# A change to a kernel

A Trainium2 kernel in Tile for eight cores. Each change is traced through the code before it is run; then its result is given, and at the end why.

## The inputs

From the reference program:

~~~python
D_MODEL = 1024
BATCH = 1
SEQ = 256
DEPTH = 2
HEAD_DIM = 64
HEADS_PER_GROUP = D_MODEL // (2 * HEAD_DIM)
ATTN_GROUPS = ((128, 1), (512, 4), (2048, 16))
N_GROUPS = len(ATTN_GROUPS)
N_ATTN_HEADS = N_GROUPS * HEADS_PER_GROUP
GROUP_WIDTH = HEADS_PER_GROUP * HEAD_DIM
ATTN_OUT = GROUP_WIDTH
BLOCK = 128
REL_BUCKETS = 32
REL_MAX_DIST = 2048
NEG = -1e30
SSM_WIDTH = D_MODEL // 2
SSM_GROUP = 16
SSM_GROUPS = SSM_WIDTH // SSM_GROUP
SSM_STATE = 64
DT_MIN = 1e-3
DT_MAX = 1e-1
D_FF = 2816
QKV_COLS = 3 * N_GROUPS * GROUP_WIDTH
IN_COLS = QKV_COLS + SSM_WIDTH + 2 * D_MODEL
N_MOD = 9
EPS = 1e-6
kernel_name = "hybrid_dilated_attn_s5_macaron_adaln"
~~~

The reference program's inputs, by name, type and shape, before any split over the cores:

~~~text
x: bfloat16 [1, 256, 1024]
c: bfloat16 [1, 1024]
w_ada: bfloat16 [2, 1024, 9216]
b_ada: bfloat16 [2, 9216]
norm_ffn1: bfloat16 [2, 1024]
w_ffn1_in: bfloat16 [2, 1024, 5632]
w_ffn1_out: bfloat16 [2, 2816, 1024]
norm_mix: bfloat16 [2, 1024]
w_in: bfloat16 [2, 1024, 7168]
rel_bias: bfloat16 [32, 24]
lam_re: bfloat16 [2, 32, 64]
lam_im: bfloat16 [2, 32, 64]
log_dt: bfloat16 [2, 32]
b_re: bfloat16 [2, 32, 64, 16]
b_im: bfloat16 [2, 32, 64, 16]
c_re: bfloat16 [2, 32, 16, 64]
c_im: bfloat16 [2, 32, 16, 64]
d_skip: bfloat16 [2, 32, 16]
w_glu: bfloat16 [2, 512, 2048]
w_attn_proj: bfloat16 [2, 512, 1024]
w_out: bfloat16 [2, 1024, 1024]
norm_ffn2: bfloat16 [2, 1024]
w_ffn2_in: bfloat16 [2, 1024, 5632]
w_ffn2_out: bfloat16 [2, 2816, 1024]
final_norm: bfloat16 [1024]
~~~

## The kernel

This version passes the check below. Parts that the changes do not touch are left out, as marked.

~~~python
import ml_dtypes
import numpy as np
import concourse.tile as tile
from concourse import bass, mybir
AF = mybir.ActivationFunctionType
ALU = mybir.AluOpType
AX = mybir.AxisListType
BF = mybir.dt.bfloat16
F16 = mybir.dt.float16
F32 = mybir.dt.float32
I32 = mybir.dt.int32
P = 128
HC = 130
D = 1024
DEPTH = 2
FF = 352
EPS = 1e-6
NEG = -1e30
GROUPS = ((128, 1), (512, 4), (2048, 16))
W8 = ("core_a", "core_b", "hbm")
TWO_PI = 6.283185
MAGIC = 12582912.0
# ... lines 23 to 43 left out
def _t5_bucket(dist):
    max_exact = 16
    d = np.maximum(dist, max_exact).astype(np.float32)
    large = max_exact + (np.log(d / max_exact) / np.log(2048 / max_exact) * (32 - max_exact)).astype(np.int32)
    large = np.minimum(large, 31)
    return np.where(dist < max_exact, dist, large).astype(np.int32)
def _bias_consts():
    onehot = np.zeros((32, 2, 7, 64), np.float32)
    mask = np.full((3, 2, 7, 64), NEG, np.float32)
    for off in range(2):
        for di in range(7):
            for n in range(63):
# ... lines 56 to 59 left out
                for g, (window, dil) in enumerate(GROUPS):
                    if d % dil == 0 and d // dil <= window // dil:
                        mask[g, off, di, n] = 0.0
    full = np.concatenate([onehot, mask], 0).transpose(0, 2, 1, 3) if False else np.concatenate([onehot, mask], 0)
    return full.reshape(35, 896).astype(ml_dtypes.bfloat16)
def kernel(tc, ins, outs):
    nc = tc.nc
    out = outs[0]
    pid = nc.sync.partition_id()
    gpid = nc.gpsimd.partition_id()
    V, S, G, T = nc.vector, nc.scalar, nc.gpsimd, nc.tensor
    groups8 = [list(range(8))]
# ... lines 72 to 79 left out
    with tc.sbuf_pool(name="wts", bufs=1) as wp, \
         tc.sbuf_pool(name="cst", bufs=1) as cp, \
         tc.sbuf_pool(name="exch", bufs=1) as ep, \
         tc.sbuf_pool(name="ada", bufs=5) as ap_, \
# ... lines 84 to 87 left out
         tc.tile_pool(name="dram", bufs=1, space=bass.MemoryType.DRAM) as dp:
        def mm(name, shape=(P, 512), dt=F32):
            return pm.tile(list(shape), dt, name=name, tag="mm")
        def sm(name, shape=(P, P), dt=F32):
            return psm.tile(list(shape), dt, name=name, tag="sm")
        def work(name, shape, dt=F32, bufs=None):
            return kp.tile(list(shape), dt, name=name, tag=name) if bufs is None else kp.tile(list(shape), dt, name=name, tag=name, bufs=bufs)
        order_cm = tc.manual_schedule()
        order_cm.__enter__()
        prep_cm = tc.sbuf_pool(name="prep", bufs=1)
        tp = prep_cm.__enter__()
        crow = cp.tile([P, 1], BF, name="crow")
        nc.scalar.dma_start(out=crow[:], in_=ins["c"][:, :].rearrange("o p -> p o"))
        pack = cp.tile([P, 321], BF, name="pack")
        nc.scalar.dma_start(out=pack[:], in_=c_pack[:, :])
        xin = cp.tile([P, 2, P], BF, name="xin")
        nc.scalar.dma_start(out=xin[:], in_=ins["x"][0].rearrange("(h t) d -> t h d", h=2))
        identb, flipb, iot = pack[:, 0:128], pack[:, 128:256], pack[:, 256:321]
        identf = cp.tile([P, P], F32, name="identf")
        identh = cp.tile([P, P], F16, name="identh")
        onesf = cp.tile([P, P], F32, name="onesf")
        V.memset(onesf[:], 1.0)
        V.tensor_copy(identf[:], identb)
        V.tensor_copy(identh[:], identb)
        badarows = cp.tile([18, P], BF, name="badarows")
        nc.sync.dma_start(
            out=badarows[:],
            in_=ins["b_ada"].rearrange("l (m e p) -> (l m) e p", m=9, e=8)[:, bass.ds(pid, 1), :].rearrange("m e p -> m (e p)"),
        )
        normrows = cp.tile([6, P], BF, name="normrows")
        for i, nm in enumerate(("norm_ffn1", "norm_mix", "norm_ffn2")):
            nc.gpsimd.dma_start(out=normrows[2 * i:2 * i + 2, :], in_=ins[nm][:, :])
        rbsel = cp.tile([35, 3], BF, name="rbsel")
        V.tensor_copy(rbsel[32:35, :], identb[32:35, 32:35])
        nc.gpsimd.dma_start(
            out=rbsel[0:32, :],
            in_=ins["rel_bias"].rearrange("b (g h) -> b g h", h=8)[:, :, bass.ds(gpid, 1)].rearrange("b g h -> b (g h)"),
        )
        oh = tp.tile([35, 896], BF, name="oh")
        nc.gpsimd.dma_start(out=oh[:], in_=c_onehot[:, :])
        lamrows = tp.tile([8, P], BF, name="lamrows")
        nc.gpsimd.dma_start(out=lamrows[0:4, :], in_=ins["lam_re"].rearrange("l (q g) p -> (l q) (g p)", g=2))
        nc.gpsimd.dma_start(out=lamrows[4:8, :], in_=ins["lam_im"].rearrange("l (q g) p -> (l q) (g p)", g=2))
        ldt = tp.tile([4, 2, 1], BF, name="ldt")
        nc.gpsimd.dma_start(out=ldt[:], in_=ins["log_dt"].rearrange("l (q g) -> (l q) g", g=2).unsqueeze(2))
        dsk = tp.tile([4, 1, 32], BF, name="dsk")
        nc.gpsimd.dma_start(out=dsk[:], in_=ins["d_skip"].rearrange("l (q g) c -> (l q) (g c)", g=2).unsqueeze(1))
        bin_ = tp.tile([P, 2, 4, 16], BF, name="bin")
        for ri, nm in enumerate(("b_re", "b_im")):
            nc.gpsimd.dma_start(out=bin_[:, ri], in_=ins[nm].rearrange("l (q g) p c -> (g p) (l q) c", g=2))
        craw = tp.tile([P, 2, 64], BF, name="craw")
        for ri, nm in enumerate(("c_re", "c_im")):
            nc.gpsimd.dma_start(out=craw[:, ri], in_=ins[nm].rearrange("l g c p -> (l g c) p"))
        sgn = cp.tile([P, 1], F32, name="sgn")
        cactf = cp.tile([P, 1], F32, name="cactf")
        cact = cp.tile([P, 2], BF, name="cact")
        S.activation(sgn[:], crow[:], AF.Tanh, scale=0.5)
        V.tensor_scalar(sgn[:], sgn[:], 0.5, 0.5, op0=ALU.mult, op1=ALU.add)
        V.tensor_tensor(cactf[:], sgn[:], crow[:], op=ALU.mult)
        V.tensor_copy(cact[:, 0:1], cactf[:])
        V.tensor_tensor(cact[:, 1:2], cactf[:], cact[:, 0:1], op=ALU.subtract)
        modown = [cp.tile([P, 9], F32, name=f"modown{l}") for l in range(2)]
        bada = cp.tile([P, 18], F32, name="bada")
        normv = cp.tile([P, 6], F32, name="normv")
        def tr_rows(dst, src, n, name):
            pt = sm(name, (P, n), BF)
            T.transpose(pt[:, :n], src, identb[0:n, 0:n])
            V.tensor_copy(dst, pt[:, :n])
        tr_rows(bada[:], badarows[:], 18, "tr_b")
        tr_rows(normv[:], normrows[:], 6, "tr_n")
        def ada_load(l, m):
            wt = ap_.tile([P, D], BF, name="adaw", tag="adaw")
            for q in range(2):
                nc.sync.dma_start(out=wt[:, q * 512:(q + 1) * 512], in_=ins["w_ada"][l, :, m * D + q * 512:m * D + (q + 1) * 512])
            return wt
        class Ada:
            def __init__(self, l, m0, m1):
                self.l, self.m0, self.m1 = l, m0, m1
                n = m1 - m0
                self.send = ep.tile([P, n, 8], F32, name=f"adas{l}_{m0}")
                self.recv = ep.tile([P, 8, n], F32, name=f"adar{l}_{m0}")
                self.w = {}
            def load(self, ms):
                for m in ms:
                    self.w[m] = ada_load(self.l, m)
            def mul(self, ms):
                for m in ms:
                    ps = sm("adap", (P, 8, 2))
                    for e in range(8):
                        T.matmul(ps[:, e, :], self.w[m][:, e * P:(e + 1) * P], cact[:], start=True, stop=True)
                    V.reduce_sum(self.send[:, m - self.m0, :], ps[:], axis=AX.X)
            def trigger(self, cc):
                s = next_sem(cc)
                inc = cc.remote_dma_broadcast_einops(self.recv[:], self.send[:], remote_sem=s, rearrange="R p m S -> S p R m")
                cc.wait_inc(s, inc, acquire=[self.recv[:]])
            def finish(self):
                l, m0, m1 = self.l, self.m0, self.m1
                V.reduce_sum(modown[l][:, m0:m1], self.recv[:].rearrange("p r m -> p m r"), axis=AX.X)
                V.tensor_tensor(modown[l][:, m0:m1], modown[l][:, m0:m1], bada[:, l * 9 + m0:l * 9 + m1], op=ALU.add)
                for i in range(m0 // 3, m1 // 3):
                    make_mod(l, i)
        def load_ffn_in(l, i):
            t = wp.tile([P, 8, 2, FF], BF, name=f"w1_{l}_{i}", tag="w1", bufs=3)
            w = ins["w_ffn1_in" if i == 0 else "w_ffn2_in"]
            for k in range(8):
                nc.sync.dma_start(
                    out=t[:, k, :, :],
                    in_=w[l, k * P:(k + 1) * P, :].rearrange("p (t c) -> p t c", t=2)[:, :, bass.ds(pid * FF, FF)],
                )
            return t
        def load_ffn_out(l, i):
            t = wp.tile([P, 3, D], BF, name=f"w2_{l}_{i}", tag="w2", bufs=3)
            w = ins["w_ffn1_out" if i == 0 else "w_ffn2_out"]
            for k in range(3):
                n = min(P, FF - k * P)
                for q in range(2):
                    nc.sync.dma_start(out=t[0:n, k, q * 512:(q + 1) * 512], in_=w[l, k * P:k * P + n, q * 512:(q + 1) * 512])
            return t
        def load_mix(l):
            w = ins["w_in"]
            wqkv = wp.tile([P, 8, 3, 3, 64], BF, name=f"wqkv{l}")
            srcq = w[l, :, 0:4608].rearrange("(k p) (i g h e) -> p k i g h e", p=P, i=3, g=3, h=8)
            for i in range(3):
                for g in range(3):
                    nc.sync.dma_start(
                        out=wqkv[:, :, g, i, :],
                        in_=srcq[:, :, i, g, bass.ds(pid, 1), :].rearrange("p k h e -> p k (h e)"),
                    )
            wu = wp.tile([P, 8, 64], BF, name=f"wu{l}")
            srcu = w[l, :, 4608:5120].rearrange("(k p) c -> p k c", p=P)
            nc.sync.dma_start(out=wu[:], in_=srcu[:, :, bass.ds(pid * 64, 64)])
            wg = wp.tile([P, 8, 2, P], BF, name=f"wg{l}")
            srcg = w[l, :, 5120:7168].rearrange("(k p) (t c) -> p k t c", p=P, t=2)
            for t in range(2):
                for k in range(0, 8, 4):
                    nc.sync.dma_start(out=wg[:, k:k + 4, t, :], in_=srcg[:, k:k + 4, t, bass.ds(pid * P, P)])
            woy = wp.tile([P, 8, 2, P], BF, name=f"woy{l}")
            nc.sync.dma_start(out=woy[0:64, :, 0, :], in_=ins["w_attn_proj"][l].rearrange("(r p) c -> p r c", p=64))
            gl = ins["w_glu"][l].rearrange("(r p) (t c) -> p r t c", p=64, t=2)
            for t in range(2):
                nc.sync.dma_start(out=woy[64:128, :, t, :], in_=gl[:, :, t, bass.ds(pid * P, P)])
            wo = wp.tile([P, 8, P], BF, name=f"wo{l}")
            srco = ins["w_out"][l].rearrange("(r p) c -> p r c", p=P)
            for r in range(0, 8, 4):
                nc.sync.dma_start(out=wo[:, r:r + 4, :], in_=srco[:, r:r + 4, :])
            return dict(qkv=wqkv, u=wu, g=wg, oy=woy, o=wo)
        xT = cp.tile([P, 2, P], F32, name="xT")
        for hf in range(2):
# ... lines 236 to 238 left out
        def ebuf(name, shape, dt=BF):
            return ep.tile(list(shape), dt, name=name)
        bufs = {}
        for l in range(DEPTH):
            for hf in range(2):
                for i in range(3):
                    bufs["st", l, i, hf] = ebuf(f"st{l}{i}{hf}", (P, 8), F32)
                    if l == 0:
                        bufs["h", l, i, hf] = ebuf(f"h{l}{i}{hf}", (P, 8, HC), F16)
                    elif i < 2:
                        bufs["h", l, i, hf] = bufs["h", 0, i, hf]
                for key, nm in ((("pr", l, 0, hf), "pr0"), (("pr", l, 1, hf), "pr1"), (("oy", l, hf), "oy"), (("mg", l, hf), "mg")):
                    if l == 1 and nm != "pr1":
                        bufs[key] = bufs[(key[0], 0) + key[2:]]
                    elif l == 0:
                        bufs[key] = ebuf(f"{nm}{l}{hf}", (P, 8, P), F16 if nm[:2] == "pr" else BF)
        for hf in range(2):
            bufs["fin", hf] = bufs["pr", 1, 0, hf]
        modc = [[None] * 3 for _ in range(2)]
        ssm = {}
        bias = {}
        def make_mod(l, i):
            t = cp.tile([P, 2], F32, name=f"modc{l}{i}")
            V.scalar_tensor_tensor(t[:, 0:1], modown[l][:, 3 * i + 1:3 * i + 2], 1.0, normv[:, 2 * i + l:2 * i + l + 1], op0=ALU.add, op1=ALU.mult)
            V.tensor_scalar(t[:, 1:2], modown[l][:, 3 * i + 2:3 * i + 3], 0.5 if i == 1 else 0.25, None, op0=ALU.mult)
            modc[l][i] = t
        def rsqrt(ssum, n, name):
            w = work("rs_" + name, (P, 6))
            V.tensor_scalar(w[:, 0:1], ssum, 1.0 / n, EPS, op0=ALU.mult, op1=ALU.add)
            V.tensor_scalar(w[:, 1:2], ssum, -0.5 / n, -0.5 * EPS, op0=ALU.mult, op1=ALU.add)
            V.tensor_scalar(w[:, 2:3].bitcast(I32), w[:, 0:1].bitcast(I32), -0.5, 1597463007.0, op0=ALU.mult, op1=ALU.add)
            y = w[:, 2:3]
            for it in range(2):
                V.scalar_tensor_tensor(w[:, 3:4], y, w[:, 1:2], y, op0=ALU.mult, op1=ALU.mult)
                V.scalar_tensor_tensor(w[:, 4 + it:5 + it], w[:, 3:4], 1.5, y, op0=ALU.add, op1=ALU.mult)
                y = w[:, 4 + it:5 + it]
            return y
        def ssm_prep():
            ldtb = tp.tile([4, 2, 64], BF, name="ldtb")
            V.tensor_copy(ldtb[:], ldt[:].to_broadcast([4, 2, 64]))
            dskb = tp.tile([4, 4, 32], BF, name="dskb")
            V.tensor_copy(dskb[:], dsk[:].to_broadcast([4, 4, 32]))
            lam = tp.tile([P, 8], F32, name="lam")
            ldtc = tp.tile([P, 4], F32, name="ldtc")
            dcol = tp.tile([P, 4], F32, name="dcol")
            tr_rows(lam[:], lamrows[:], 8, "tr_lam")
            tr_rows(ldtc[:], ldtb[:].rearrange("a g p -> a (g p)"), 4, "tr_ldt")
            tr_rows(dcol[:], dskb[:].rearrange("a j c -> a (j c)"), 4, "tr_d")
            lre, lim = lam[:, 0:4], lam[:, 4:8]
            dt = tp.tile([P, 4], F32, name="dt")
            S.activation(dt[:], ldtc[:], AF.Exp)
            lr = tp.tile([P, 4], F32, name="lr")
            V.tensor_tensor(lr[:], lre, dt[:], op=ALU.mult)
            f1 = tp.tile([P, 4], F32, name="f1")
            V.tensor_tensor(f1[:], lim, dt[:], op=ALU.mult)
            V.tensor_scalar(f1[:], f1[:], 1.0 / (2 * np.pi), None, op0=ALU.mult)
            def frac(dst, src, tmp):
                V.tensor_scalar(tmp, src, MAGIC, -MAGIC, op0=ALU.add, op1=ALU.add)
                V.tensor_tensor(dst, src, tmp, op=ALU.subtract)
            tmp4 = tp.tile([P, 4], F32, name="tmp4")
            frac(f1[:], f1[:], tmp4[:])
            ph = tp.tile([P, 4, 4, 2], F32, name="ph")
            pht = tp.tile([P, 4, 4, 2], F32, name="pht")
            mag = tp.tile([P, 4, 4], F32, name="mag")
            for m in range(4):
                V.tensor_scalar(ph[:, m, :, 0], f1[:], float(m + 1), 0.25, op0=ALU.mult, op1=ALU.add)
                V.tensor_scalar(ph[:, m, :, 1], f1[:], float(m + 1), None, op0=ALU.mult)
                S.activation(mag[:, m, :], lr[:], AF.Exp, scale=float(m + 1))
            frac(ph[:], ph[:], pht[:])
            tph = tp.tile([P, 2, 4, 65], F32, name="tph")
            tpt = tp.tile([P, 2, 4, 65], F32, name="tpt")
            f4 = tp.tile([P, 4], F32, name="f4")
            V.tensor_scalar(f4[:], f1[:], 4.0, None, op0=ALU.mult)
# ... lines 312 to 314 left out
            frac(tph[:, 1], tph[:, 1], tpt[:, 1])
            V.tensor_scalar(tph[:, 0], tph[:, 1], 0.25, None, op0=ALU.add)
            frac(tph[:, 0], tph[:, 0], tpt[:, 0])
            tcs = cp.tile([P, 2, 4, 65], F32, name="tcs")
            S.activation(tcs[:], tph[:], AF.Sin, scale=TWO_PI)
            S.activation(ph[:], ph[:], AF.Sin, scale=TWO_PI)
            S.activation(tmp4[:], tmp4[:], AF.Exp)
            yield
            tsg = cp.tile([P, 2, 4, 65], F32, name="tsg")
            V.tensor_scalar(tsg[:, 0], tcs[:, 1], -1.0, None, op0=ALU.mult)
            V.tensor_copy(tsg[:, 1], tcs[:, 1])
            apw = tp.tile([P, 4, 2, 4], F32, name="apw")
            for ri in range(2):
                V.tensor_tensor(apw[:, :, ri, :], mag[:], ph[:, :, :, ri], op=ALU.mult)
            den = tp.tile([P, 4], F32, name="den")
            am1 = tp.tile([P, 4], F32, name="am1")
            fre = tp.tile([P, 2, 4], F32, name="fre")
            V.tensor_tensor(den[:], lre, lre, op=ALU.mult)
# ... lines 333 to 341 left out
            V.tensor_tensor(tmp4[:], am1[:], lim, op=ALU.mult)
            V.tensor_tensor(fre[:, 1], fre[:, 1], tmp4[:], op=ALU.subtract)
            V.tensor_tensor(fre[:, 1], fre[:, 1], den[:], op=ALU.mult)
            nat = tp.tile([P, 4, 2, 4, 2, 16], BF, name="nat")
            G.memset(nat[:], 0.0)
            bb = tp.tile([P, 2, 4, 16], F32, name="bb")
            t1 = tp.tile([P, 4, 16], F32, name="bt1")
            t2 = tp.tile([P, 4, 16], F32, name="bt2")
            def bc16(ap):
                return ap.unsqueeze(2).to_broadcast([P, 4, 16])
            def cmul(are, aim, bre, bim, bcast, out_re, out_im, ta, tb, halves):
                V.tensor_tensor(ta, bre, bcast(are), op=ALU.mult)
                V.tensor_tensor(tb, bim, bcast(aim), op=ALU.mult)
                for lo, hi in halves:
                    V.tensor_tensor(out_re(lo), ta[lo:hi], tb[lo:hi], op=ALU.subtract)
                V.tensor_tensor(ta, bim, bcast(are), op=ALU.mult)
                V.tensor_tensor(tb, bre, bcast(aim), op=ALU.mult)
                for lo, hi in halves:
                    V.tensor_tensor(out_im(lo), ta[lo:hi], tb[lo:hi], op=ALU.add)
            cmul(fre[:, 0], fre[:, 1], bin_[:, 0], bin_[:, 1], bc16, lambda lo: bb[:, 0], lambda lo: bb[:, 1], t1[:], t2[:], [(0, P)])
            for ri in range(2):
                for g in range(2):
                    V.tensor_copy(nat[64 * g:64 * g + 64, :, ri, 3, g, :], bb[64 * g:64 * g + 64, ri])
            for m in range(3):
                cmul(apw[:, m, 0, :], apw[:, m, 1, :], bb[:, 0], bb[:, 1], bc16,
                     lambda lo: nat[lo:lo + 64, :, 0, 2 - m, lo // 64, :], lambda lo: nat[lo:lo + 64, :, 1, 2 - m, lo // 64, :],
                     t1[:], t2[:], [(0, 64), (64, 128)])
            yield
            wz = cp.tile([P, 4, 2, P], BF, name="wz")
            for q in range(4):
                pt = sm("wztr", (P, 2, P), BF)
                for ri in range(2):
                    T.transpose(pt[:, ri, :], nat[:, q, ri].rearrange("p j g c -> p (j g c)"), identb)
                V.tensor_copy(wz[:, q], pt[:])
            gsel = tp.tile([P, 2], F32, name="gsel")
            V.reduce_sum(gsel[:], identf[:].rearrange("p (a g c) -> p g a c", a=4, g=2), axis=AX.XY)
            crows = tp.tile([P, 2, P], BF, name="crows")
            for g in range(2):
                V.tensor_scalar(crows[:, :, g * 64:(g + 1) * 64], craw[:], gsel[:, g:g + 1], None, op0=ALU.mult)
            ct = tp.tile([P, 2, 4, 32], F32, name="ct")
            for ri in range(2):
                pt = sm("ctr", (P, P), BF)
                T.transpose(pt[:], crows[:, ri], identb)
                V.tensor_copy(ct[:, ri].rearrange("p a c -> p (a c)"), pt[:])
            yield
            ca = cp.tile([P, 4, 2, 8, 32], BF, name="ca")
            G.memset(ca[:], 0.0)
            V.tensor_copy(ca[:, :, 0, 3, :], ct[:, 0])
            V.tensor_scalar(ca[:, :, 1, 3, :], ct[:, 1], -1.0, None, op0=ALU.mult)
            u1 = tp.tile([P, 4, 32], F32, name="cu1")
            u2 = tp.tile([P, 4, 32], F32, name="cu2")
            for m in range(4):
                if m == 2:
                    yield
                ar = apw[:, m, 0, :].unsqueeze(2).to_broadcast([P, 4, 32])
                ai = apw[:, m, 1, :].unsqueeze(2).to_broadcast([P, 4, 32])
                V.tensor_tensor(u1[:], ct[:, 0], ar, op=ALU.mult)
                V.tensor_tensor(u2[:], ct[:, 1], ai, op=ALU.mult)
                V.tensor_tensor(ca[:, :, 0, 4 + m, :], u1[:], u2[:], op=ALU.subtract)
                V.tensor_tensor(u1[:], ct[:, 0], ai, op=ALU.mult)
                V.tensor_tensor(u2[:], ct[:, 1], ar, op=ALU.mult)
                V.scalar_tensor_tensor(ca[:, :, 1, 4 + m, :], u1[:], -1.0, u2[:], op0=ALU.mult, op1=ALU.subtract)
            yield
            tin = cp.tile([P, 4, P], BF, name="tin")
            for q in range(4):
                pt = sm("tin", (P, P))
                for j in range(4):
                    for ri in range(2):
                        T.matmul(
                            pt[j * 32:(j + 1) * 32, :],
                            nat[:, q, ri, 3].rearrange("p g c -> p (g c)"),
                            ca[:, q, ri, 3 - j:7 - j, :].rearrange("p m c -> p (m c)"),
                            start=(ri == 0), stop=(ri == 1),
                        )
                V.scalar_tensor_tensor(tin[:, q, :], identf[:], dcol[:, q:q + 1], pt[:], op0=ALU.mult, op1=ALU.add)
            mg = cp.tile([P, 2, 2, 2, 33], F32, name="mg")
            V.memset(mg[:], 0.0)
            for l in range(2):
                for ri in range(2):
                    V.tensor_copy(mg[:, l, ri, :, 1:33], mag[:, 3, 2 * l:2 * l + 2].unsqueeze(2).to_broadcast([P, 2, 32]))
            yield
            ssm.update(wz=wz, ca=ca, tin=tin, mg=mg, tcs=tcs, tsg=tsg)
        def bias_prep():
            vals = tp.tile([3, 14, 64], BF, name="bvals")
            for i in range(2):
                pb = mm("pbias", (3, 7, 64))
                T.matmul(pb[:], rbsel[:], oh[:, i * 448:(i + 1) * 448], start=True, stop=True)
                V.tensor_copy(vals[:, 7 * i:7 * i + 7, :], pb[:])
            vd = dp.tile([14, 3, 64], BF, name="vd")
            nc.scalar.dma_start(out=vd[:].rearrange("m g n -> g m n"), in_=vals[:])
            for bt in range(2):
                b = cp.tile([P, 4, 3, 64], BF, name=f"brev{bt}")
                bf = b[:].rearrange("p a g n -> p (a g n)")
                for j in range(4):
                    a = vd[:]
                    src = bass.AP(a.tensor, a.offset + (bt * 7 + 3 - j) * 192, [[1, 32], [1, 736]])
                    nc.scalar.dma_start(out=bf[j * 32:(j + 1) * 32, 0:736], in_=src)
                bias[bt] = b
        ctx = {}
        def sem_of(cc):
            return cc.sems[ctx["n"]]
        def next_sem(cc):
            s = cc.sems[ctx["n"]]
            ctx["n"] += 1
            return s
        def gather(cc, dst, src):
            s = next_sem(cc)
            pat = "R p f -> S p R f" if len(dst.shape) == 3 else "R p f -> S p (R f)"
            inc = cc.remote_dma_broadcast_einops(dst, src, remote_sem=s, repeat=pat)
            cc.wait_inc(s, inc, acquire=[dst])
        Rb, Rc = {}, {}
        def stat(cc, l, i, hf):
            sq = work("sq", (P, P), bufs=1)
            S.activation(sq[:], xT[:, hf, :], AF.Square)
            ps = sm("pstat", (P, 1))
            T.matmul(ps[:], sq[:], onesf[:, 0:1], start=True, stop=True)
            st = work("st", (P, 1))
            V.tensor_copy(st[:], ps[:])
            gather(cc, bufs["st", l, i, hf][:], st[:])
        def norm(cc, l, i, hf):
            hb = work("hb", (P, HC), F16)
            V.tensor_scalar(hb[:, 0:P], xT[:, hf, :], modc[l][i][:, 0:1], None, op0=ALU.mult)
            V.tensor_copy(hb[:, P:HC], modown[l][:, 3 * i:3 * i + 1].to_broadcast([P, 2]))
            gather(cc, bufs["h", l, i, hf][:], hb[:])
        def rms(l, i, hf):
            ss = work("ss", (P, 1))
            V.reduce_sum(ss[:], bufs["st", l, i, hf][:], axis=AX.X)
            r = rsqrt(ss[:], D, f"n{hf}")
            pr = sm("prb", (P, P))
            T.matmul(pr[:], r.to_broadcast([P, P]), identf[:], start=True, stop=True)
            rb = work(f"rb{hf}", (P, P))
            S.activation(rb[:], pr[:], AF.Copy)
            Rb[hf], Rc[hf] = rb, r
        def times_r(dst, src, hf, n, k):
            V.tensor_tensor(dst, src[0:n, :, 0:P], Rb[hf][0:n, :].unsqueeze(1).to_broadcast([n, k, P]), op=ALU.mult)
            b = work(f"bcol{k}", (P, k), bufs=4)
            S.activation(b[0:n], src[0:n, :, P], AF.Copy)
            return b
        acts = {}
        def ffn_in(cc, l, i, hf):
            h = bufs["h", l, 2 * i, hf]
            wa = w1[l, i]
            act = work("act", (P, 3, P), F16)
            acts[hf] = act
            for ti in range(3):
                n = min(P, FF - ti * P)
                ab = mm("ab", (P, 2, HC))
                for s in range(2):
                    for r in range(8):
                        T.matmul(ab[0:n, s, 0:P + 1], wa[:, r, s, ti * P:ti * P + n], h[:, r, 0:P + 1], start=(r == 0), stop=(r == 7))
                if ti == 0:
                    rms(l, 2 * i, hf)
                t1 = work("t1", (P, 2, P))
                b = times_r(t1[0:n], ab, hf, n, 2)
                S.activation(t1[0:n, 0, :], t1[0:n, 0, :], AF.Identity, bias=b[0:n, 0:1])
                th = work("th", (P, P))
                S.activation(th[0:n], t1[0:n, 0, :], AF.Tanh, scale=0.5)
                m = work("fm", (P, P))
                V.scalar_tensor_tensor(m[0:n], th[0:n], 1.0, t1[0:n, 0, :], op0=ALU.add, op1=ALU.mult)
                V.scalar_tensor_tensor(act[0:n, ti, :], t1[0:n, 1, :], b[0:n, 1:2], m[0:n], op0=ALU.add, op1=ALU.mult)
        def ffn_out(cc, l, i, hf):
            wb = w2[l, i]
            act = acts[hf]
            send = work("prs", (P, 8, P), F16)
            for half in range(2):
                pp = mm("pp", (P, 4, P))
                for m in range(4):
                    mt = half * 4 + m
                    for ti in range(3):
                        n = min(P, FF - ti * P)
                        T.matmul(pp[:, m, :], wb[0:n, ti, mt * P:(mt + 1) * P], act[0:n, ti, :], start=(ti == 0), stop=(ti == 2))
                if half == 0:
                    S.activation(send[:, 0:4, :], pp[:], AF.Copy)
                else:
                    V.tensor_copy(send[:, 4:6, :], pp[:, 0:2, :])
                    S.activation(send[:, 6:8, :], pp[:, 2:4, :], AF.Copy)
            recv = bufs["pr", l, i, hf]
            s = next_sem(cc)
            inc = cc.remote_dma_broadcast_einops(recv[:], send[:], remote_sem=s, rearrange="R p S f -> S p R f")
            cc.wait_inc(s, inc, acquire=[recv[:]])
        def ffn_red(cc, l, i, hf):
            recv = bufs["pr", l, i, hf]
            pr = sm("pred", (P, P))
            for r in range(8):
                T.matmul(pr[:], identh[:], recv[:, r, :], start=(r == 0), stop=(r == 7))
            if l == DEPTH - 1 and i == 1:
                V.scalar_tensor_tensor(
                    xn[:, hf, :].rearrange("p (k j) -> p j k", j=4), pr[:].rearrange("p (j k) -> p j k", j=4), modc[l][2 * i][:, 1:2],
                    xT[:, hf, :].rearrange("p (j k) -> p j k", j=4), op0=ALU.mult, op1=ALU.add)
            else:
                V.scalar_tensor_tensor(xT[:, hf, :], pr[:], modc[l][2 * i][:, 1:2], xT[:, hf, :], op0=ALU.mult, op1=ALU.add)
        kTs, Vs, carry = {}, {}, {}
        mst = {}
        def mix_in(cc, l, hf):
            h = bufs["h", l, 1, hf]
            W = wm[l]
            pqk = mm("pqk", (P, 3, HC))
            for g in range(3):
                for r in range(8):
                    T.matmul(pqk[:, g, 0:P + 1], W["qkv"][:, r, g, 0:2, :].rearrange("p i e -> p (i e)"), h[:, r, 0:P + 1], start=(r == 0), stop=(r == 7))
            rms(l, 1, hf)
            qk = work("qk", (P, 3, P))
            b = times_r(qk[:], pqk, hf, P, 3)
            V.tensor_scalar(b[0:64], b[0:64], 0.125, None, op0=ALU.mult)
            qT = work("qT", (64, 3, P), F16)
            kT = work("kT", (64, 3, P), F16, bufs=4)
            for g in range(3):
                S.activation(qT[:, g, :], qk[0:64, g, :], AF.Identity, bias=b[0:64, g:g + 1], scale=0.125)
                V.tensor_scalar(kT[:, g, :], qk[64:128, g, :], b[64:128, g:g + 1], None, op0=ALU.add)
            kTs[l, hf] = kT
# ... lines 552 to 574 left out
        def mix_soft(cc, l, hf):
# ... lines 576 to 579 left out
            for n_, (kb, bt) in enumerate(kbs):
                lg = pat.tile([P, 3, P], F32, name="lg", tag="lg")
# ... lines 582 to 629 left out
            def tab(t, ri, lo):
                return t[:, ri, 2 * l:2 * l + 2, lo:lo + 32]
# ... lines 632 to 674 left out
        def mix_gates(cc, l, hf):
            h = bufs["h", l, 1, hf]
            W = wm[l]
# ... lines 678 to 690 left out
        def mix_proj(cc, l, hf):
            W = wm[l]
# ... lines 693 to 711 left out
        def mix_out(cc, l, hf):
            W = wm[l]
            mall = bufs["mg", l, hf]
            pw = sm("pw", (P, P))
            for r in range(8):
                T.matmul(pw[:], W["o"][:, r, :], mall[:, r, :], start=(r == 0), stop=(r == 7))
            V.scalar_tensor_tensor(xT[:, hf, :], pw[:], modc[l][1][:, 1:2], xT[:, hf, :], op0=ALU.mult, op1=ALU.add)
        def final(cc, hf):
# ... lines 720 to 726 left out
            sqs = lp.tile([P, D], BF, name="fsq", tag="fsq", bufs=1)
            ss = work("fss", (P, 1))
            S.activation(sqs[:], fl, AF.Square, accum_out=ss[:])
            r = rsqrt(ss[:], D, "f")
            res = lp.tile([P, D], BF, name="fres", tag="fres", bufs=2)
            V.scalar_tensor_tensor(res[:], fl, r, fnorm[:], op0=ALU.mult, op1=ALU.mult)
            nc.sync.dma_start(out=out[0, hf * P:(hf + 1) * P, :], in_=res[:])
        A, B = 0, 1
        def mixing(cc, l, fill, tail):
            mix_in(cc, l, A)
            fill()
            mix_scan(cc, l, A)
            mix_soft(cc, l, A)
            mix_gates(cc, l, A)
            mix_av(cc, l, A)
            mix_ssm_out(cc, l, A)
            mix_in(cc, l, B)
            mix_scan(cc, l, B)
            mix_soft(cc, l, B)
            mix_proj(cc, l, A)
            mix_gates(cc, l, B)
            mix_av(cc, l, B)
            mix_ssm_out(cc, l, B)
            mix_out(cc, l, A)
            norm(cc, l, 2, A)
            stat(cc, l, 2, A)
            tail()
            mix_proj(cc, l, B)
        def red(cc, l, i, hf, nxt):
            ffn_red(cc, l, i, hf)
            if nxt is None:
                final(cc, hf)
            else:
                norm(cc, nxt[0], nxt[1], hf)
                stat(cc, nxt[0], nxt[1], hf)
        a0, a0b, a0c = Ada(0, 0, 3), Ada(0, 3, 6), Ada(0, 6, 9)
        a1 = Ada(1, 0, 9)
        shared = [b[:] for key, b in bufs.items() if key[0] != "fin" and key[1] == 0] + [a.recv[:] for a in (a0, a0b, a0c, a1)]
        w1, w2, wm = {}, {}, {}
        prep = ssm_prep()
        a0.load(range(0, 3))
        w1[0, 0] = load_ffn_in(0, 0)
        a0b.load(range(3, 6))
        w2[0, 0] = load_ffn_out(0, 0)
        with tc.collective(replica_groups=groups8, shared_outs=shared, sems=24) as cc:
            ctx["n"] = 0
            for hf in (A, B):
                stat(cc, 0, 0, hf)
            a0.mul(range(0, 3))
            a0.trigger(cc)
            bias_prep()
            next(prep)
            a0.finish()
            for hf in (A, B):
                norm(cc, 0, 0, hf)
            next(prep)
            a0c.load(range(6, 9))
            wm[0] = load_mix(0)
            w1[0, 1] = load_ffn_in(0, 1)
            w2[0, 1] = load_ffn_out(0, 1)
            a0b.mul(range(3, 6))
            a0b.trigger(cc)
            ffn_in(cc, 0, 0, A)
            next(prep)
            ffn_out(cc, 0, 0, A)
            a0b.finish()
            next(prep)
            ffn_in(cc, 0, 0, B)
            next(prep)
            red(cc, 0, 0, A, (0, 1))
            a0c.mul(range(6, 9))
            a0c.trigger(cc)
            ffn_out(cc, 0, 0, B)
            a0c.finish()
            next(prep)
            for _ in prep:
                pass
            mixing(cc, 0, lambda: red(cc, 0, 0, B, (0, 1)), lambda: None)
            a1.load(range(0, 5))
            ffn_in(cc, 0, 1, A)
            mix_out(cc, 0, B)
            norm(cc, 0, 2, B)
            stat(cc, 0, 2, B)
            ffn_out(cc, 0, 1, A)
            a1.mul(range(0, 5))
            a1.load(range(5, 9))
            ffn_in(cc, 0, 1, B)
            a1.mul(range(5, 9))
            a1.trigger(cc)
            ffn_out(cc, 0, 1, B)
            a1.finish()
            ffn_red(cc, 0, 1, A)
            ffn_red(cc, 0, 1, B)
# ... lines 820 to 822 left out
        for hf in range(2):
            bufs["h", 1, 2, hf] = lp.tile([P, 8, HC], F16, name=f"h12{hf}")
            bufs["pr", 1, 1, hf] = lp.tile([P, 8, P], F16, name=f"pr1{hf}")
        xn = lp.tile([P, 2, P], F32, name="xn")
        fnorm = lp.tile([P, D], BF, name="fnorm")
        w1[1, 0] = load_ffn_in(1, 0)
        w2[1, 0] = load_ffn_out(1, 0)
        wm[1] = load_mix(1)
        w1[1, 1] = load_ffn_in(1, 1)
        w2[1, 1] = load_ffn_out(1, 1)
        nc.sync.dma_start(out=fnorm[:], in_=ins["final_norm"][:].partition_broadcast(P))
        shared1 = [b[:] for key, b in bufs.items() if key[0] != "fin" and key[1] == 1]
        with tc.collective(replica_groups=groups8, shared_outs=shared1, sems=24) as cc:
            ctx["n"] = 0
            for hf in (A, B):
                norm(cc, 1, 0, hf)
                stat(cc, 1, 0, hf)
            ffn_in(cc, 1, 0, A)
            ffn_out(cc, 1, 0, A)
            ffn_in(cc, 1, 0, B)
            red(cc, 1, 0, A, (1, 1))
            ffn_out(cc, 1, 0, B)
            mixing(cc, 1, lambda: red(cc, 1, 0, B, (1, 1)), lambda: None)
            ffn_in(cc, 1, 1, A)
            mix_out(cc, 1, B)
            norm(cc, 1, 2, B)
            stat(cc, 1, 2, B)
            ffn_out(cc, 1, 1, A)
            ffn_in(cc, 1, 1, B)
            red(cc, 1, 1, A, None)
            ffn_out(cc, 1, 1, B)
            red(cc, 1, 1, B, None)
        late_cm.__exit__(None, None, None)
        order_cm.__exit__(None, None, None)
~~~

## The check

Each version is built for the chip and then run in the instruction-level simulator with its race detector on. The run must end, and the outputs must be finite and agree with the reference within bounds. A version can fail by a data race, a semaphore race, a deadlock, NaN or inf, wrong values, a read of memory that it has not written, or a refusal by the build. The simulator fills memory that was never written with NaN and refuses most reads of bytes that still belong to an earlier tile. Tile gives a tile its slot at its first write; tiles of one tag take their slots in the order in which the code first writes them, while other ready work may be reordered; a deadlock over slots is found when the kernel is built. The race detector takes semaphore waits and drains, with what follows from them, as order. Queue order serves between TensorE's matmuls and transposes, except in the row-tile case below; on another engine it does not order a compute instruction's write after an earlier compute instruction's read, whatever the distance. It also counts as data races, when nothing orders them, two engines on one PSUM bank and 32-partition quadrant, reads included; two matmuls from different row tiles of one tiling mode into one bank and quadrant; and two Pool instructions in which different Q7 cores both read or both write the same 16 partitions, the cores being counted from each operand's start partition. A wait on an engine's compute instruction covers its earlier compute instructions. Most reads of SBUF or PSUM bytes last written under another tensor's name are refused, padding included.

## Change 1, to the kernel above

~~~diff
--- before.py
+++ after.py
@@ -102,11 +102,20 @@
         nc.scalar.dma_start(out=pack[:], in_=c_pack[:, :])
         xin = cp.tile([P, 2, P], BF, name="xin")
         nc.scalar.dma_start(out=xin[:], in_=ins["x"][0].rearrange("(h t) d -> t h d", h=2))
+        lamrows = tp.tile([8, P], BF, name="lamrows")
+        nc.scalar.dma_start(out=lamrows[0:4, :], in_=ins["lam_re"].rearrange("l (q g) p -> (l q) (g p)", g=2))
+        nc.scalar.dma_start(out=lamrows[4:8, :], in_=ins["lam_im"].rearrange("l (q g) p -> (l q) (g p)", g=2))
+        ldt = tp.tile([4, 2, 1], BF, name="ldt")
+        nc.scalar.dma_start(out=ldt[:], in_=ins["log_dt"].rearrange("l (q g) -> (l q) g", g=2).unsqueeze(2))
         identb, flipb, iot = pack[:, 0:128], pack[:, 128:256], pack[:, 256:321]
         identf = cp.tile([P, P], F32, name="identf")
         identh = cp.tile([P, P], F16, name="identh")
         onesf = cp.tile([P, P], F32, name="onesf")
         V.memset(onesf[:], 1.0)
+        nat = tp.tile([P, 4, 2, 4, 2, 16], BF, name="nat")
+        V.memset(nat[:], 0.0)
+        ca = cp.tile([P, 4, 2, 8, 32], BF, name="ca")
+        V.memset(ca[:], 0.0)
         V.tensor_copy(identf[:], identb)
         V.tensor_copy(identh[:], identb)
         badarows = cp.tile([18, P], BF, name="badarows")
@@ -125,11 +134,6 @@
         )
         oh = tp.tile([35, 896], BF, name="oh")
         nc.gpsimd.dma_start(out=oh[:], in_=c_onehot[:, :])
-        lamrows = tp.tile([8, P], BF, name="lamrows")
-        nc.gpsimd.dma_start(out=lamrows[0:4, :], in_=ins["lam_re"].rearrange("l (q g) p -> (l q) (g p)", g=2))
-        nc.gpsimd.dma_start(out=lamrows[4:8, :], in_=ins["lam_im"].rearrange("l (q g) p -> (l q) (g p)", g=2))
-        ldt = tp.tile([4, 2, 1], BF, name="ldt")
-        nc.gpsimd.dma_start(out=ldt[:], in_=ins["log_dt"].rearrange("l (q g) -> (l q) g", g=2).unsqueeze(2))
         dsk = tp.tile([4, 1, 32], BF, name="dsk")
         nc.gpsimd.dma_start(out=dsk[:], in_=ins["d_skip"].rearrange("l (q g) c -> (l q) (g c)", g=2).unsqueeze(1))
         bin_ = tp.tile([P, 2, 4, 16], BF, name="bin")
@@ -262,15 +266,16 @@
             V.scalar_tensor_tensor(t[:, 0:1], modown[l][:, 3 * i + 1:3 * i + 2], 1.0, normv[:, 2 * i + l:2 * i + l + 1], op0=ALU.add, op1=ALU.mult)
             V.tensor_scalar(t[:, 1:2], modown[l][:, 3 * i + 2:3 * i + 3], 0.5 if i == 1 else 0.25, None, op0=ALU.mult)
             modc[l][i] = t
-        def rsqrt(ssum, n, name):
+        def rsqrt(ssum, n, name, E=None):
+            E = E or V
             w = work("rs_" + name, (P, 6))
-            V.tensor_scalar(w[:, 0:1], ssum, 1.0 / n, EPS, op0=ALU.mult, op1=ALU.add)
-            V.tensor_scalar(w[:, 1:2], ssum, -0.5 / n, -0.5 * EPS, op0=ALU.mult, op1=ALU.add)
-            V.tensor_scalar(w[:, 2:3].bitcast(I32), w[:, 0:1].bitcast(I32), -0.5, 1597463007.0, op0=ALU.mult, op1=ALU.add)
+            E.tensor_scalar(w[:, 0:1], ssum, 1.0 / n, EPS, op0=ALU.mult, op1=ALU.add)
+            E.tensor_scalar(w[:, 1:2], ssum, -0.5 / n, -0.5 * EPS, op0=ALU.mult, op1=ALU.add)
+            E.tensor_scalar(w[:, 2:3].bitcast(I32), w[:, 0:1].bitcast(I32), -0.5, 1597463007.0, op0=ALU.mult, op1=ALU.add)
             y = w[:, 2:3]
             for it in range(2):
-                V.scalar_tensor_tensor(w[:, 3:4], y, w[:, 1:2], y, op0=ALU.mult, op1=ALU.mult)
-                V.scalar_tensor_tensor(w[:, 4 + it:5 + it], w[:, 3:4], 1.5, y, op0=ALU.add, op1=ALU.mult)
+                E.scalar_tensor_tensor(w[:, 3:4], y, w[:, 1:2], y, op0=ALU.mult, op1=ALU.mult)
+                E.scalar_tensor_tensor(w[:, 4 + it:5 + it], w[:, 3:4], 1.5, y, op0=ALU.add, op1=ALU.mult)
                 y = w[:, 4 + it:5 + it]
             return y
         def ssm_prep():
@@ -292,6 +297,7 @@
             f1 = tp.tile([P, 4], F32, name="f1")
             V.tensor_tensor(f1[:], lim, dt[:], op=ALU.mult)
             V.tensor_scalar(f1[:], f1[:], 1.0 / (2 * np.pi), None, op0=ALU.mult)
+            yield
             def frac(dst, src, tmp):
                 V.tensor_scalar(tmp, src, MAGIC, -MAGIC, op0=ALU.add, op1=ALU.add)
                 V.tensor_tensor(dst, src, tmp, op=ALU.subtract)
@@ -305,6 +311,7 @@
                 V.tensor_scalar(ph[:, m, :, 1], f1[:], float(m + 1), None, op0=ALU.mult)
                 S.activation(mag[:, m, :], lr[:], AF.Exp, scale=float(m + 1))
             frac(ph[:], ph[:], pht[:])
+            yield
             tph = tp.tile([P, 2, 4, 65], F32, name="tph")
             tpt = tp.tile([P, 2, 4, 65], F32, name="tpt")
             f4 = tp.tile([P, 4], F32, name="f4")
@@ -315,6 +322,7 @@
             frac(tph[:, 1], tph[:, 1], tpt[:, 1])
             V.tensor_scalar(tph[:, 0], tph[:, 1], 0.25, None, op0=ALU.add)
             frac(tph[:, 0], tph[:, 0], tpt[:, 0])
+            yield
             tcs = cp.tile([P, 2, 4, 65], F32, name="tcs")
             S.activation(tcs[:], tph[:], AF.Sin, scale=TWO_PI)
             S.activation(ph[:], ph[:], AF.Sin, scale=TWO_PI)
@@ -326,6 +334,7 @@
             apw = tp.tile([P, 4, 2, 4], F32, name="apw")
             for ri in range(2):
                 V.tensor_tensor(apw[:, :, ri, :], mag[:], ph[:, :, :, ri], op=ALU.mult)
+            yield
             den = tp.tile([P, 4], F32, name="den")
             am1 = tp.tile([P, 4], F32, name="am1")
             fre = tp.tile([P, 2, 4], F32, name="fre")
@@ -342,8 +351,7 @@
             V.tensor_tensor(tmp4[:], am1[:], lim, op=ALU.mult)
             V.tensor_tensor(fre[:, 1], fre[:, 1], tmp4[:], op=ALU.subtract)
             V.tensor_tensor(fre[:, 1], fre[:, 1], den[:], op=ALU.mult)
-            nat = tp.tile([P, 4, 2, 4, 2, 16], BF, name="nat")
-            G.memset(nat[:], 0.0)
+            yield
             bb = tp.tile([P, 2, 4, 16], F32, name="bb")
             t1 = tp.tile([P, 4, 16], F32, name="bt1")
             t2 = tp.tile([P, 4, 16], F32, name="bt2")
@@ -363,12 +371,15 @@
                 for g in range(2):
                     V.tensor_copy(nat[64 * g:64 * g + 64, :, ri, 3, g, :], bb[64 * g:64 * g + 64, ri])
             for m in range(3):
+                yield
                 cmul(apw[:, m, 0, :], apw[:, m, 1, :], bb[:, 0], bb[:, 1], bc16,
                      lambda lo: nat[lo:lo + 64, :, 0, 2 - m, lo // 64, :], lambda lo: nat[lo:lo + 64, :, 1, 2 - m, lo // 64, :],
                      t1[:], t2[:], [(0, 64), (64, 128)])
             yield
             wz = cp.tile([P, 4, 2, P], BF, name="wz")
             for q in range(4):
+                if q:
+                    yield
                 pt = sm("wztr", (P, 2, P), BF)
                 for ri in range(2):
                     T.transpose(pt[:, ri, :], nat[:, q, ri].rearrange("p j g c -> p (j g c)"), identb)
@@ -384,15 +395,12 @@
                 T.transpose(pt[:], crows[:, ri], identb)
                 V.tensor_copy(ct[:, ri].rearrange("p a c -> p (a c)"), pt[:])
             yield
-            ca = cp.tile([P, 4, 2, 8, 32], BF, name="ca")
-            G.memset(ca[:], 0.0)
             V.tensor_copy(ca[:, :, 0, 3, :], ct[:, 0])
             V.tensor_scalar(ca[:, :, 1, 3, :], ct[:, 1], -1.0, None, op0=ALU.mult)
             u1 = tp.tile([P, 4, 32], F32, name="cu1")
             u2 = tp.tile([P, 4, 32], F32, name="cu2")
             for m in range(4):
-                if m == 2:
-                    yield
+                yield
                 ar = apw[:, m, 0, :].unsqueeze(2).to_broadcast([P, 4, 32])
                 ai = apw[:, m, 1, :].unsqueeze(2).to_broadcast([P, 4, 32])
                 V.tensor_tensor(u1[:], ct[:, 0], ar, op=ALU.mult)
@@ -404,6 +412,7 @@
             yield
             tin = cp.tile([P, 4, P], BF, name="tin")
             for q in range(4):
+                yield
                 pt = sm("tin", (P, P))
                 for j in range(4):
                     for ri in range(2):
@@ -427,15 +436,17 @@
                 pb = mm("pbias", (3, 7, 64))
                 T.matmul(pb[:], rbsel[:], oh[:, i * 448:(i + 1) * 448], start=True, stop=True)
                 V.tensor_copy(vals[:, 7 * i:7 * i + 7, :], pb[:])
+            yield
             vd = dp.tile([14, 3, 64], BF, name="vd")
             nc.scalar.dma_start(out=vd[:].rearrange("m g n -> g m n"), in_=vals[:])
+            yield
             for bt in range(2):
                 b = cp.tile([P, 4, 3, 64], BF, name=f"brev{bt}")
                 bf = b[:].rearrange("p a g n -> p (a g n)")
                 for j in range(4):
                     a = vd[:]
                     src = bass.AP(a.tensor, a.offset + (bt * 7 + 3 - j) * 192, [[1, 32], [1, 736]])
-                    nc.scalar.dma_start(out=bf[j * 32:(j + 1) * 32, 0:736], in_=src)
+                    nc.sync.dma_start(out=bf[j * 32:(j + 1) * 32, 0:736], in_=src)
                 bias[bt] = b
         ctx = {}
         def sem_of(cc):
@@ -450,6 +461,11 @@
             inc = cc.remote_dma_broadcast_einops(dst, src, remote_sem=s, repeat=pat)
             cc.wait_inc(s, inc, acquire=[dst])
         Rb, Rc = {}, {}
+        background = []
+        def bg(n=1):
+            for _ in range(n):
+                if background and next(background[0], background) is background:
+                    background.pop(0)
         def stat(cc, l, i, hf):
             sq = work("sq", (P, P), bufs=1)
             S.activation(sq[:], xT[:, hf, :], AF.Square)
@@ -466,7 +482,7 @@
         def rms(l, i, hf):
             ss = work("ss", (P, 1))
             V.reduce_sum(ss[:], bufs["st", l, i, hf][:], axis=AX.X)
-            r = rsqrt(ss[:], D, f"n{hf}")
+            r = rsqrt(ss[:], D, f"n{hf}", G)
             pr = sm("prb", (P, P))
             T.matmul(pr[:], r.to_broadcast([P, P]), identf[:], start=True, stop=True)
             rb = work(f"rb{hf}", (P, P))
@@ -483,22 +499,30 @@
             wa = w1[l, i]
             act = work("act", (P, 3, P), F16)
             acts[hf] = act
-            for ti in range(3):
-                n = min(P, FF - ti * P)
-                ab = mm("ab", (P, 2, HC))
-                for s in range(2):
-                    for r in range(8):
-                        T.matmul(ab[0:n, s, 0:P + 1], wa[:, r, s, ti * P:ti * P + n], h[:, r, 0:P + 1], start=(r == 0), stop=(r == 7))
-                if ti == 0:
-                    rms(l, 2 * i, hf)
-                t1 = work("t1", (P, 2, P))
-                b = times_r(t1[0:n], ab, hf, n, 2)
-                S.activation(t1[0:n, 0, :], t1[0:n, 0, :], AF.Identity, bias=b[0:n, 0:1])
-                th = work("th", (P, P))
-                S.activation(th[0:n], t1[0:n, 0, :], AF.Tanh, scale=0.5)
-                m = work("fm", (P, P))
-                V.scalar_tensor_tensor(m[0:n], th[0:n], 1.0, t1[0:n, 0, :], op0=ALU.add, op1=ALU.mult)
-                V.scalar_tensor_tensor(act[0:n, ti, :], t1[0:n, 1, :], b[0:n, 1:2], m[0:n], op0=ALU.add, op1=ALU.mult)
+            prev = None
+            for ti in range(4):
+                cur = None
+                if ti < 3:
+                    n = min(P, FF - ti * P)
+                    ab = mm("ab", (P, 2, HC))
+                    for s in range(2):
+                        for r in range(8):
+                            T.matmul(ab[0:n, s, 0:P + 1], wa[:, r, s, ti * P:ti * P + n], h[:, r, 0:P + 1], start=(r == 0), stop=(r == 7))
+                    if ti == 0:
+                        rms(l, 2 * i, hf)
+                    t1 = work("t1", (P, 2, P))
+                    b = times_r(t1[0:n], ab, hf, n, 2)
+                    S.activation(t1[0:n, 0, :], t1[0:n, 0, :], AF.Identity, bias=b[0:n, 0:1])
+                    th = work("th", (P, P))
+                    S.activation(th[0:n], t1[0:n, 0, :], AF.Tanh, scale=0.5)
+                    cur = (n, ti, t1, b, th)
+                bg()
+                if prev is not None:
+                    n, tj, t1, b, th = prev
+                    m = work("fm", (P, P))
+                    V.scalar_tensor_tensor(m[0:n], th[0:n], 1.0, t1[0:n, 0, :], op0=ALU.add, op1=ALU.mult)
+                    V.scalar_tensor_tensor(act[0:n, tj, :], t1[0:n, 1, :], b[0:n, 1:2], m[0:n], op0=ALU.add, op1=ALU.mult)
+                prev = cur
         def ffn_out(cc, l, i, hf):
             wb = w2[l, i]
             act = acts[hf]
@@ -763,46 +787,49 @@
         a1 = Ada(1, 0, 9)
         shared = [b[:] for key, b in bufs.items() if key[0] != "fin" and key[1] == 0] + [a.recv[:] for a in (a0, a0b, a0c, a1)]
         w1, w2, wm = {}, {}, {}
-        prep = ssm_prep()
+        prep, biasp = ssm_prep(), bias_prep()
         a0.load(range(0, 3))
         w1[0, 0] = load_ffn_in(0, 0)
+        w2[0, 0] = load_ffn_out(0, 0)
         a0b.load(range(3, 6))
-        w2[0, 0] = load_ffn_out(0, 0)
         with tc.collective(replica_groups=groups8, shared_outs=shared, sems=24) as cc:
             ctx["n"] = 0
+            background.append(prep)
             for hf in (A, B):
                 stat(cc, 0, 0, hf)
+            bg(1)
             a0.mul(range(0, 3))
             a0.trigger(cc)
-            bias_prep()
-            next(prep)
+            next(biasp)
+            next(biasp)
+            bg(4)
             a0.finish()
             for hf in (A, B):
                 norm(cc, 0, 0, hf)
-            next(prep)
+            next(biasp, None)
             a0c.load(range(6, 9))
             wm[0] = load_mix(0)
             w1[0, 1] = load_ffn_in(0, 1)
             w2[0, 1] = load_ffn_out(0, 1)
+            a1.load(range(0, 5))
+            w1[1, 0] = load_ffn_in(1, 0)
+            w2[1, 0] = load_ffn_out(1, 0)
+            wm[1] = load_mix(1)
+            bg(1)
+            ffn_in(cc, 0, 0, A)
             a0b.mul(range(3, 6))
             a0b.trigger(cc)
-            ffn_in(cc, 0, 0, A)
-            next(prep)
             ffn_out(cc, 0, 0, A)
             a0b.finish()
-            next(prep)
+            bg(2)
             ffn_in(cc, 0, 0, B)
-            next(prep)
             red(cc, 0, 0, A, (0, 1))
             a0c.mul(range(6, 9))
+            ffn_out(cc, 0, 0, B)
             a0c.trigger(cc)
-            ffn_out(cc, 0, 0, B)
             a0c.finish()
-            next(prep)
-            for _ in prep:
-                pass
+            bg(100)
             mixing(cc, 0, lambda: red(cc, 0, 0, B, (0, 1)), lambda: None)
-            a1.load(range(0, 5))
             ffn_in(cc, 0, 1, A)
             mix_out(cc, 0, B)
             norm(cc, 0, 2, B)
@@ -810,6 +837,8 @@
             ffn_out(cc, 0, 1, A)
             a1.mul(range(0, 5))
             a1.load(range(5, 9))
+            w1[1, 1] = load_ffn_in(1, 1)
+            w2[1, 1] = load_ffn_out(1, 1)
             ffn_in(cc, 0, 1, B)
             a1.mul(range(5, 9))
             a1.trigger(cc)
@@ -825,11 +854,6 @@
             bufs["pr", 1, 1, hf] = lp.tile([P, 8, P], F16, name=f"pr1{hf}")
         xn = lp.tile([P, 2, P], F32, name="xn")
         fnorm = lp.tile([P, D], BF, name="fnorm")
-        w1[1, 0] = load_ffn_in(1, 0)
-        w2[1, 0] = load_ffn_out(1, 0)
-        wm[1] = load_mix(1)
-        w1[1, 1] = load_ffn_in(1, 1)
-        w2[1, 1] = load_ffn_out(1, 1)
         nc.sync.dma_start(out=fnorm[:], in_=ins["final_norm"][:].partition_broadcast(P))
         shared1 = [b[:] for key, b in bufs.items() if key[0] != "fin" and key[1] == 1]
         with tc.collective(replica_groups=groups8, shared_outs=shared1, sems=24) as cc:
~~~

### Trace

**Step 1. The hunks in order.**
- Top: `lamrows` and `ldt` loads move from `nc.gpsimd` to `nc.scalar`. `nat` (pool prep) and `ca` (pool cst) are now made here, with `V.memset`.
- `rsqrt` gains `E`; `rms` passes `G`. It touches tags `rs_n0`, `rs_n1` and `ss`.
- `ssm_prep`: more `yield`s; the two `G.memset` lines are gone.
- `bias_prep` becomes a generator; its `brev` loads move from `nc.scalar` to `nc.sync`.
- `background` and `bg` are new.
- `ffn_in`: four trips, the last two V instructions delayed by one trip (tags `t1`, `th`, `bcol2`, `fm`, `act`).
- Driver: `a0b.mul/trigger` and `a0c.trigger` move, `a1.load` and the layer 1 weights load earlier (tags `adaw`, `w1`, `w2`, wm names).

**Step 2. Early `nat` and `ca`.** Does any write reach them before the zeroing? Both memsets are traced before `prep = ssm_prep()` exists. The names are read by closure and no printed line of `ssm_prep` assigns them now. The 1024 bf16 elements of `nat` are zeroed by V, and the fills of `nat` and `ca` are V instructions that Tile orders after it. `tp` is open already, since `prep_cm.__enter__()` comes earlier. Zero blocks such as `ca[:, :, 0, 0:3]` are written before `tin` reads them.

**Step 3. `lamrows`, `ldt`.** The same bytes are written, by HWDGE with no cast (BF tiles; the source dtype was acceptable to a plain copy). The readers are `tr_rows` and the `ldtb` copy, in the first segment of prep, which come after these DMAs in code. The move closes at that.

**Step 4. Segments of prep by hand.** The yields count thus: 1 after `f1`, 2 after `frac(ph)`, 3 after `tph`, 4 the old one after `Exp`, 5 after `apw`, 6 after `fre`, 7 to 9 in the `cmul` loop, 10 before `wz`, 11 to 13 inside it, 14 after `ct`, 15 to 18 in the `ca` loop, 19, 20 to 23 in `tin`, 24 after `mg`.
The driver takes `bg(1)` to 1, `bg(4)` to 5, `bg(1)` to 6, `ffn_in` A with four calls to 10, `bg(2)` to 12, `ffn_in` B to 16, then `bg(100)` to the end, where the sentinel pops the generator. So `ssm.update` runs before `mixing`, and later `bg()` calls find an empty list. Could a PSUM tile be held over a yield? Each `pt` is allocated after its yield and copied out by V before the next. None is held.

**Step 5. `bias_prep`.** `next(biasp)` twice reaches the second yield, after the `vd` store; `next(biasp, None)` runs both `brev` loads. `bias[0]` and `bias[1]` exist before `mixing`. The store is on the scalar queue, the loads now on sync: is there a wait? The load source is a hand-built `bass.AP(a.tensor, ...)`. The Trainium skill's DMA page says two DMAs on one queue are not ordered without a completion wait, and for this store and the loads that read it the check counts only a completion wait, so the earlier scalar/scalar pair must already have carried a wait derived from the `vd` tensor. That dependency follows the bytes, not the queue. The last element read is 10·192 + 31 + 735 = 2686, inside 2688.

**Step 6. `rsqrt` on Pool.** Operands are `ss` and `w`, both SBUF fp32 in `kp`, never PSUM, so the no-PSUM rule of GpSimd holds. All start at partition 0 over 128 partitions, so core k handles the same sixteen partitions in each instruction; no cross-core overlap arises. V writes `ss`, and T reads `w` through `r.to_broadcast`; Tile puts semaphores on both, and on the Pool to Pool chain.
Values: the int32 step `-0.5 * bits + 1597463007.0` is fp32 arithmetic, as the skill says for the ordinary elementwise path of GpSimd; the exact integer add is named only for `TENSOR_TENSOR`. The rounding is the same in kind as on V and two Newton steps follow. Whether `scalar_tensor_tensor` is accepted on Pool, the Trainium skill does not say. This stays a residual doubt, not a finding.

**Step 7. `ffn_in` pipelined.** Trips: ti=0 makes t1(0), b(0), th(0), prev None. ti=1 makes t1(1) while V has yet to read t1(0), then finishes 0. ti=2 makes t1(2), finishes 1. ti=3 only finishes 2, with n=96. Two tiles of `t1` and `th` live at once. With one slot V would write t1(1) ahead of the V read that frees t1(0), a cycle. The default `bufs` of `kp` is in left-out lines. However, `work("sq", ..., bufs=1)` sets one by hand, pointing to a default above one. With two slots t1(2) takes the slot of t1(0), freed in trip 1 earlier in V's order. `bcol2` has `bufs=4`. Each `ab` bank is read by `times_r` in its own trip, so `mm` is not held longer. `act[0:n, tj, :]` gets all three blocks before `ffn_out`.

**Step 8. `adaw` slots, five.** Tiles in write order: 1-3 a0, 4-6 a0b, 7-9 a0c, 10-14 a1 m0-4, 15-18 a1 m5-8. Tile 6 waits for `a0.mul` m0, tile 9 for `a0b.mul` m3, tile 12 for `a0c.mul` m6, tile 14 for m8. So sync halts at tile 12 until after `red(cc, 0, 0, A, ...)`. Does anything before `a0c.mul` need sync work queued behind tile 12? Printed work behind it is tiles 13-14, `w1[1,0]`, `w2[1,0]`, `wm[1]`, used only in layer 1 or, for a1, after `mixing`. `wm[0]`, `w1[0,1]` and `w2[0,1]` stand ahead of the halt. The `brev` loads stand behind tile 6 only, freed by `a0.mul`, which needs neither. Tile 9 halts until `a0b.mul`, now after `ffn_in` A, which needs `w1[0,0]`, loaded earlier. If remote sends were issued from sync, the `ffn_out` A send would sit behind tile 12 and T would stall; the issuing engine of `remote_dma_broadcast_einops` is not printed, so no cycle is shown.

**Step 9. `w1`, `w2`, wm.** `w1` has three slots: (0,0), (0,1), (1,0) fill them; (1,1) takes the slot of (0,0), last read in `ffn_in(0,0,B)`, long before. `w2` likewise after `ffn_out(0,0,B)`. The `wm[1]` names end in 1, so they have their own space. No shape grows and the pool is the same.

**Step 10. Semaphores and finishes.** `next_sem` is called as often as before, each index once, in the same order on all cores. `a0b.finish` precedes `red(..., (0, 1))`, whose `norm` reads `modc[0][1]`; `a0c.finish` precedes `norm(cc, 0, 2, A)`. Each wait follows its send in code, and a0c's send after `ffn_out` B holds nothing earlier.

**Step 11. Weighing.** No certain fault was met. The possible ones are a Pool refusal of `scalar_tensor_tensor` (H) and a slot cycle (D) through unseen `bufs` or an unseen remote-send engine. The riskiest new access is tile 12 of `adaw`, closed by `a0c.mul(range(6, 9))`, which depends on no printed sync work behind it. The forecast is a pass.

Verdict before the run: it passes the check (chance of passing: 77 in 100).

### Result

The version was refused by the build.

~~~text
ValueError: I-559: Engine Pool is invalid for TensorScalarPtr instruction. Must be DVE. A scalar_tensor_tensor runs only on the Vector engine (DVE), and the compiler refuses the program. Use nc.vector.scalar_tensor_tensor
~~~

## Trying a fix

Step 6 left open, as a doubt, whether Pool accepts `scalar_tensor_tensor`; the message settles it. The TensorScalarPtr instruction that it names comes from the two `E.scalar_tensor_tensor` lines in the loop of `rsqrt`. `rms` now calls `rsqrt(ss[:], D, f"n{hf}", G)`, so `E` is Pool, and each call would put four of them there, two in each of two trips. `final` passes no engine and stays on V. That new argument in `rms` set the fault off. A repair that keeps the loop on Pool must form `y * w1 * y` and `(w3 + 1.5) * y` from instructions that Pool takes. Splitting each fused instruction in two, through column 3 of `w`, keeps the change's Pool placement. Moving the loop back to V would undo it. The other printed `scalar_tensor_tensor` calls name V.

~~~diff
--- before.py
+++ after.py
@@ -275,6 +275,8 @@
             y = w[:, 2:3]
             for it in range(2):
-                E.scalar_tensor_tensor(w[:, 3:4], y, w[:, 1:2], y, op0=ALU.mult, op1=ALU.mult)
-                E.scalar_tensor_tensor(w[:, 4 + it:5 + it], w[:, 3:4], 1.5, y, op0=ALU.add, op1=ALU.mult)
+                E.tensor_tensor(w[:, 3:4], y, w[:, 1:2], op=ALU.mult)
+                E.tensor_tensor(w[:, 3:4], w[:, 3:4], y, op=ALU.mult)
+                E.tensor_scalar(w[:, 3:4], w[:, 3:4], 1.5, None, op0=ALU.add)
+                E.tensor_tensor(w[:, 4 + it:5 + it], w[:, 3:4], y, op=ALU.mult)
                 y = w[:, 4 + it:5 + it]
             return y
~~~

No `scalar_tensor_tensor` reaches Pool any more, and the same fp32 products and sum are formed in the same order. Every operand starts at partition 0, so the Q7 cores keep their own partitions, and Tile orders the reuse of column 3. No tile or byte is added. What remains is whether Pool takes the immediate `tensor_scalar` on int32 views, and a slot cycle in `adaw` or `t1` that the refusal may have hidden. A pass is more likely. Chance of passing: 73 in 100.

The patched version passed the check.

The run confirms that Pool takes the immediate `tensor_scalar` lines, the int32 one included, and that no slot cycle was hidden; the patched version was not run on a chip. The patch cures the fault. It gives up fusion: eight instructions for four in the loop of each `rsqrt`, also in `final` on V. "Moving the loop back to V would undo it" is too wide: the three earlier `E.tensor_scalar` lines would stay on Pool.

## Why change 1 failed

The case turns on which engine an instruction may run on, and the rule comes from the build's own message: a `scalar_tensor_tensor` runs only on the Vector engine. Before the change, both lines in the loop of `rsqrt` named `V`, so no caller could send them elsewhere. The parameter `E` removed that protection.

On a chip. The build refuses this version, so no program exists and nothing reaches a chip.

The trace in hindsight. Step 6 stopped short. It checked memory space, partitions and the int32 arithmetic, then left the acceptance of `scalar_tensor_tensor` on Pool as "a residual doubt, not a finding". Step 11 listed it again as possible, wrote that no certain fault was met, named tile 12 of `adaw` as the riskiest new access and forecast a pass.

What the printed code showed: before the change, every printed `scalar_tensor_tensor` is called on `V`. Pool is printed with `memset`, DMA starts and `partition_id`, with no arithmetic. The change thus put an instruction on an engine where the passing kernel gives no example of it, and that instruction is met on every build. The slot doubts hung on unseen lines; this one hung on two printed lines.

Step 5 inferred a wait on the `vd` tensor from the earlier version passing. The patched version, which keeps the sync loads, passed the race detector, so the conclusion held, though the argument did not prove it. The slot cycles weighed in steps 7 and 8 did not occur in that version either.

To carry over. When a change moves a helper from Vector to another engine, check each instruction kind in it for whether that engine accepts it: here, on Pool, `tensor_tensor` and `tensor_scalar` with immediates were accepted and `scalar_tensor_tensor` was refused.
